# A change to a kernel

A Trainium2 kernel in Tile. Each change is traced through the code before it is run; then its result is given, and at the end why.

## The inputs

From the reference program:

~~~python
D_MODEL = 1024
BATCH = 1
SEQ = 1024
DEPTH = 1
DEC_BATCH = 8
DEC_SEQ = 1
PAST_LEN = 1024
PAGE_SIZE = 128
HEAD_DIM = 64
N_HEADS_A = D_MODEL // 128
N_KV_A = N_HEADS_A // 4
GROUP_A = N_HEADS_A // N_KV_A
CMP_BLK = 32
CMP_STRIDE = 16
SLC_BLK = 64
N_SEL = 16
WINDOW = 512
Q_BLOCK = 128
C_CONV = D_MODEL // 2
CONV_W = 31
N_MEM = 256
N_HEADS_M = 4
D_FF = ((8 * D_MODEL // 3 + 127) // 128) * 128
FFN_CONV_W = 3
ROPE_THETA = 500000.0
ROPE_DIM = HEAD_DIM // 4
EPS = 1e-6
BIG = 1e9
N_ROW_COMP = 4
Q_A_COLS = N_HEADS_A * HEAD_DIM
KV_A_COLS = 3 * 2 * N_KV_A * HEAD_DIM
GATE_A_COLS = 3 * N_HEADS_A
GLU_COLS = 2 * C_CONV
Q_M_COLS = N_HEADS_M * HEAD_DIM
MERGE_COLS = 3 * D_MODEL
IN_COLS = Q_A_COLS + KV_A_COLS + GATE_A_COLS + GLU_COLS + Q_M_COLS + MERGE_COLS
kernel_name = 'nsa_conformer_memory_hybrid_step'
~~~

The reference program's inputs, by name, type and shape:

~~~text
x_prompt: float32 [1, 1024, 1024]
x_sample: float32 [8, 1, 1024]
cache_nsa: float32 [1, 80, 128, 4, 2, 64]
cache_win: float32 [1, 8, 512, 2, 2, 64]
cache_conv: float32 [1, 8, 30, 512]
cache_ffn: float32 [1, 8, 2, 2816]
cache_mem: float32 [1, 8, 256, 2, 4, 64]
page_table: int32 [8, 8]
mem_prompt: float32 [1, 256, 1024]
norm_attn: float32 [1, 1024]
w_in: float32 [1, 1024, 5656]
q_norm: float32 [1, 64]
k_norm: float32 [1, 3, 64]
cmp_pe: float32 [1, 2, 32, 64]
w_cmp: float32 [1, 2, 32, 64, 64]
w_o_nsa: float32 [1, 512, 1024]
conv_w: float32 [1, 31, 512]
conv_b: float32 [1, 512]
conv_ln_g: float32 [1, 512]
conv_ln_b: float32 [1, 512]
w_o_conv: float32 [1, 512, 1024]
norm_mem: float32 [1, 1024]
w_mem_kv: float32 [1, 1024, 512]
mq_norm: float32 [1, 64]
mk_norm: float32 [1, 64]
w_o_mem: float32 [1, 256, 1024]
w_out: float32 [1, 1024, 1024]
norm_ffn: float32 [1, 1024]
w_ffn_up: float32 [1, 1024, 5632]
ffn_conv_w: float32 [1, 3, 2816]
ffn_conv_b: float32 [1, 2816]
w_ffn_down: float32 [1, 2816, 1024]
~~~

## The kernel

This version passes the check below. Parts that the changes do not touch are left out, as marked.

~~~python
# ... lines 1 to 3 stand in the diff
import concourse.tile as tile
from concourse import mybir
F = mybir.dt.float32
R = mybir.dt.float32r
I32 = mybir.dt.int32
AF = mybir.ActivationFunctionType
OP = mybir.AluOpType
AX = mybir.AxisListType
PSUM = bass.MemoryType.PSUM
DRAM = bass.MemoryType.DRAM
T = 1032
TS = 1024
NB = 8
TW = 344
TH = 516
TP_ = 258
# ... lines 20 to 25 left out
for _n, _w in (("na", 8), ("nf", 8), ("nm", 8), ("qg", 1), ("kc", 1), ("ks", 1), ("kw", 1), ("mq", 1), ("mk", 1),
# ... lines 27 to 33 left out
class Op:
    pass
class Plan:
    LAT = {("PE", "ACT"): 200, ("PE", "DVE"): 290, ("ACT", "DVE"): 150, ("ACT", "PE"): 280, ("DVE", "PE"): 260,
# ... lines 38 to 44 stand in the diff
        return hasattr(x, "tensor") and hasattr(x, "ap")
    def box(self, x):
        t, ap, off = x.tensor, x.ap, x.offset
# ... lines 48 to 54 stand in the diff
        return "sbuf", (p, p + ap[0][1], f, f + 1 + sum((n - 1) * abs(s) for s, n in ap[1:])), (start, end, t.name)
    def touch(self, o, name, box, tile, write):
        t = tile if tile else (box[2], box[3], name)
        for part in range(t[0] // 512, (t[1] - 1) // 512 + 1):
            l = self.acc.setdefault((name, part), [])
            for b, q, w, u in l:
                if (write or w) and q is not o:
                    if u[2] == t[2]:
                        hit = b[0] < box[1] and box[0] < b[1] and b[2] < box[3] and box[2] < b[3]
                    else:
                        hit = u[0] < t[1] and t[0] < u[1]
                    if hit:
                        o.deps[q] = o.deps.get(q, False) or (w and not write)
            if write:
                l[:] = [e for e in l if not (box[0] <= e[0][0] and e[0][1] <= box[1] and
                                             (box[2] <= e[3][0] and e[3][1] <= box[3] if e[3][2] != t[2] else
                                              box[2] <= e[0][2] and e[0][3] <= box[3]))]
            l.append((box, o, write, t))
    def record(self, eng, method, f, a, k):
# ... lines 74 to 79 stand in the diff
        if "accum_out" in k:
            outs.append(k["accum_out"])
        if method == "tensor_tensor_reduce":
            outs.append(a[7])
        ins = [x for x in list(a[1:7]) + [v for n, v in k.items() if n not in ("out", "accum_out")] if self.is_ap(x)]
        if "in_offset" in k:
            ins.append(k["in_offset"].ap)
        for x in ins:
            self.touch(o, *self.box(x), False)
# ... lines 89 to 95 stand in the diff
        o.port = self.shared(eng, method, outs, ins)
        o.alts = None
        self.new.append(o)
        return o, outs, ins
    def record_any(self, forms):
        o, outs, ins = self.record(*forms[0])
        o.alts = {}
        for eng, method, f, a, k in forms:
# ... lines 104 to 109 stand in the diff
        self.new.append(o)
    @staticmethod
    def cost(eng, method, a, k, outs, ins):
        def size(x):
# ... lines 114 to 116 left out
        aps = sum(1 for x in ins if size(x) == 1 and n > 1)
        if "dma" in method:
            x = outs[0]
            return (1040.0, 3000) if eng == "POOL" else (max(500.0, math.prod(x.shape) / 89.0), 2000)
        if eng == "PE":
# ... lines 122 to 126 left out
        if eng == "ACT":
            return 0.8333 * n + (50.0 if psum else 92.0) + 95.0 * aps + (93.0 if "accum_out" in k else 0.0), 0
        if eng == "POOL":
# ... lines 130 to 133 left out
    def shared(eng, method, outs, ins):
        if eng == "POOL":
            return "dma" not in method
        if eng != "DVE":
            return False
        big = [x for x in ins if math.prod(x.shape[1:]) > 1 or math.prod(outs[0].shape[1:]) == 1]
        n = sum(1 for x in big if bass.MemoryType.PSUM not in str(x.space))
        return n > 1 or (n == 1 and len(big) == 1 and method in ("tensor_copy", "tensor_scalar") and bass.MemoryType.PSUM not in str(outs[0].space))
    def flush(self):
        users, heaps, n = {}, {}, 0
        self.held = {"DVE": 0.0, "POOL": 0.0}
        for o in self.new:
            o.left = len(o.deps)
            for q in o.deps:
# ... lines 148 to 153 stand in the diff
            for e, l in self.wait.items():
                f = self.free.get(e, 0.0)
                l = [o for o in l if o.alts is None or self.first(e, o)]
                if not l:
                    continue
                t = max(f, min(o.ready[e] for o in l))
                l = [o for o in l if o.ready[e] <= t + SLK[e]]
                o = min(l, key=lambda o: (o.prio, o.n))
                if e in OTHER and self.port(e, o) and self.held[OTHER[e]] > t + 100.0:
                    l = [x for x in l if not self.port(e, x) and max(t, x.ready[e]) + self.ns(e, x) <= self.held[OTHER[e]] + 100.0]
                    if l:
                        o = min(l, key=lambda o: (o.prio, o.n))
# ... lines 166 to 169 left out
            for x in (o.alts or (e,)):
                self.wait[x].remove(o)
            port = self.port(e, o)
            if o.alts:
                o.eng, (o.fn, o.ns, o.lat, o.port) = e, o.alts[e]
            if port and e in OTHER:
                t = max(t, self.held[OTHER[e]])
                self.held[e] = t + o.ns
            self.done.append(o)
            o.end = self.free[e] = t + o.ns
            o.fn()
            n -= 1
            for u in users.pop(o, ()):
# ... lines 183 to 188 stand in the diff
    @staticmethod
    def ns(e, o):
        return o.alts[e][1] if o.alts else o.ns
    def enter(self, o):
        o.ready = {e: max([self.after(q, e, raw) for q, raw in o.deps.items()] or [0.0]) for e in (o.alts or (o.eng,))}
        for e in o.ready:
            self.wait.setdefault(e, []).append(o)
    def finish(self, x, o):
        t = max(self.free.get(x, 0.0), o.ready[x])
        for q in self.wait[x]:
            if q is not o and (q.prio, q.n) < (o.prio, o.n) and q.ready[x] <= t:
                t += self.ns(x, q)
        if x in OTHER and o.alts[x][3]:
            t = max(t, self.held[OTHER[x]])
        t += o.alts[x][1]
        if x == "POOL" and o.alts[x][3]:
            u = max(self.free.get("POOL", 0.0), o.ready[x], self.held["DVE"])
            apart = max(0.0, self.free.get("DVE", 0.0) - u) if self.held["DVE"] < self.free.get("DVE", 0.0) else 0.0
            mine = 0.0
            for q in self.wait.get("DVE", ()):
                if q is not o and q.ready["DVE"] <= u + o.alts[x][1]:
                    if self.port("DVE", q):
                        mine += self.ns("DVE", q)
                    elif not q.alts:
                        apart += self.ns("DVE", q)
            t += PEN * min(mine, max(0.0, o.alts[x][1] - apart))
        return t
    def first(self, e, o):
        end = self.finish(e, o)
        for x in o.alts:
            if x != e and self.finish(x, o) < end:
                return False
        return True
    def after(self, q, e, raw):
        if q.eng == e and not raw:
            return q.end
        return q.end + q.lat + self.LAT.get((q.eng, e), 200)
OTHER = {"DVE": "POOL", "POOL": "DVE"}
PEN = 1.0
class Engine:
    def __init__(self, plan, name, eng):
        self._p, self._n, self._e = plan, name, eng
    def __getattr__(self, method):
        f = getattr(self._e, method)
        if not self._p.on:
            return f
        return lambda *a, **k: self._p.record(self._n, method, f, a, k)
class Arena:
    def __init__(self, nc, words, table):
        self.nc, self.table, self.live, self.count, self.at, self.twin = nc, table, {}, 0, {}, {}
        self.base = -(-nc.sbuf_base // 32) * 32
        nc.alloc_sbuf_tensor("slab", [128, words], F)
    def tensor(self, name, shape, dtype, word):
        self.count += 1
        x = self.nc.alloc_sbuf_tensor_at(f"{name}_{self.count}", list(shape), dtype, offset=self.base + 4 * word).ap()
# ... lines 244 to 249 left out
class Scope:
    def __init__(self, arena, name):
        self.arena, self.name, self.tiles, self.turn = arena, name, {}, {}
        self.at, self.end = arena.table[name]
        self.start = self.at
        for n, x in arena.live.items():
            assert self.end <= x.start or x.end <= self.start, (name, n)
        arena.live[name] = self
    def tile(self, shape, dtype, name, bufs=1):
        l = self.tiles.setdefault(name, [])
        i = self.turn.get(name, -1) + 1
        self.turn[name] = i
        if i < bufs:
            n = math.prod(shape[1:])
            s = self.at
            self.at += -(-n // 8) * 8
            assert self.at <= self.end, (self.name, self.at - self.start)
            x = self.arena.tensor(name, shape, dtype, s)
            l.append(x)
        return l[i % min(bufs, len(l))]
    def close(self):
# ... lines 271 to 280 stand in the diff
        return self.names[name][i % len(self.names[name])]
def drain(g):
    for _ in g:
# ... lines 284 to 306 left out
LAY = {"cp": (0, 1496), "rp": (1496, 6616), "rw": (6616, 8152), "fs": (6616, 8152), "xb": (28792, 37048), "xt": (8152, 24664),
       "x4": (24664, 28792), "wp": (24664, 28792), "x2": (37048, 45304), "us": (45304, 47904), "wx": (47904, 52512),
       "v1": (52512, 53200), "fa": (37048, 42216), "g0a": (8152, 16408), "g0b": (28792, 37048), "g1a": (16408, 28792),
       "g1b": (50464, 52528), "ga": (43240, 45304), "acc": (37048, 43240), "acc0": (45824, 47904), "ra": (45304, 45824),
       "rb": (52528, 53200), "hpool": (8152, 25784), "yp": (8152, 24664),
       **{n: (25784 + a, 25784 + a + b) for n, (a, b) in _REL.items()}}
B4 = {'S': (4, 5, 6), 'PT': (2, 3, 1), 'PV': (7,), 'pj': (0,)}
# ... lines 314 to 320 stand in the diff
def _body(tc, nc, d, top):
    dp = top.enter_context(tc.tile_pool(name="dp", bufs=1, space=DRAM))
    plan = Plan()
    arena = Arena(nc, WORDS, LAY)
    plan.at = arena.at
    bank = Banks(top.enter_context(tc.tile_pool(name="psum", bufs=1, space=PSUM)))
    bank.use(pj=(0, 1), tr=(2, 3), S=(4, 5), nn=(6,), sm=(7,))
    cp, rp, rw = [Scope(arena, n) for n in ("cp", "rp", "rw")]
    act, vec, pool, pe, sp = [Engine(plan, n, e) for n, e in (("ACT", nc.scalar), ("DVE", nc.vector), ("POOL", nc.gpsimd),
                                                              ("PE", nc.tensor), ("SP", nc.sync))]
    ET = mybir.EngineType
    MANUAL = {ET.PE, ET.Activation, ET.DVE, ET.Pool}
    plan.on = True
    def table(name):
        plan.table("ACT", lambda: tc.keep_in_program_order(nc.scalar.preload_act_table_set(name)))
    def hi(e, out, in_, scale=None):
        if e == "a":
            act.activation(out, in_, AF.Copy, scale=1.0 if scale is None else scale)
        elif e == "p":
            pool.tensor_scalar(out, in_, 1.0 if scale is None else scale, 0.0, op0=OP.mult, op1=OP.add)
        elif scale is None:
# ... lines 342 to 346 left out
    def either(*forms):
        plan.record_any([(e._n, m, getattr(e._e, m), a, k) for e, m, a, k in forms])
    def hi_(out, in_, engines="ap"):
        f = {"a": (act, "activation", (out, in_, AF.Copy), dict(scale=1.0)),
# ... lines 351 to 360 left out
    def halves2(z, x, f):
        act.activation(z, f, AF.Copy, scale=V("hs"))
# ... lines 363 to 378 left out
    def add_chunk(ap, n):
        ids = []
        for k0 in range(0, n, 4):
            m = min(4, n - k0)
            ids.append((len(specs), k0, m))
            specs.append((ap[:, k0:k0 + m], m))
        return ids
    LEAD = 3
    ws = {"dma": 0, "split": 0, "engines": E0, "lead": LEAD}
# ... lines 388 to 395 left out
        plan.prio = keep
        wt_tiles[i] = t
    def w_split(i):
# ... lines 399 to 409 left out
        plan.prio = keep
    def w_get(i):
        while ws["split"] < min(i + ws["lead"], len(specs)):
            while ws["dma"] < min(ws["split"] + 3, len(specs)):
                w_dma(ws["dma"])
                ws["dma"] += 1
            w_split(ws["split"])
            ws["split"] += 1
        while ws["dma"] < min(ws["split"] + 3, len(specs)):
            w_dma(ws["dma"])
            ws["dma"] += 1
        assert ws["split"] - i <= 5
        return w_tiles[i]
    def mm3(ps, wh, wl, xh, xl, start, stop, **k):
        pe.matmul(ps, wh, xh, start=start, stop=False, **k)
        pe.matmul(ps, wh, xl, start=False, stop=False, **k)
        pe.matmul(ps, wl, xh, start=False, stop=stop, **k)
    def unit(ids, ps, X, ks):
        c, nth = 0.0, 0
        for (i, k0, n) in ids:
            mine = [k for k in range(k0, k0 + n) if k in ks]
            if not mine:
                continue
            wh, wl = w_get(i)
            for k in mine:
                xh, xl = X(k)
                mm3(ps, wh[:, k - k0], wl[:, k - k0], xh, xl, k == ks[0], k == ks[-1])
# ... lines 437 to 461 left out
    xD = dp.tile([2, 8, 128, TH], F, name="xD")
# ... lines 463 to 471 left out
            return d.wmem[m]
        return d.w_in[{"a": W_A, "b": W_B, "qm": W_QM, "q": W_Q, "kv": W_KV, "gm": W_GM}[s] + m]
    for n in order:
# ... lines 475 to 480 stand in the diff
    vec.memset(nrm, 1.0)
    tiles = [(0, 128), (128, 128), (256, 88)]
    xns = {}
# ... lines 484 to 492 left out
    for _ in range(2):
# ... lines 494 to 512 left out
    def norm_in(t, gain, hh, hl):
        x = xns.pop(t)
        ts = tiles[:3 if t < 3 else 2]
        w = sum(n for _, n in ts)
        for i, (o, n) in enumerate(ts):
            junk = xp_.tile([128, 1024], F, name="junk")
            act.activation(junk[:n], x[:n, i], AF.Square, accum_out=nrm[:n, 3 * t + i, 0:1])
        c = slice(3 * t, 3 * t + len(ts))
        rstd(nrm[:, c, 0], 1.0 / 1024, nrm[:, c, 1], nrm[:, c, 2], len(ts))
        for i, (o, n) in enumerate(ts):
            a = (x[:n, i], x[:n, i], nrm[:n, 3 * t + i, 2:3], 1.0)
            either(*[(e, "tensor_scalar", a, dict(op0=OP.mult, op1=OP.mult)) for e in (pool, vec)])
        for k in range(8):
            tr = bank(("tr", "S")[k % 2])
            for i, (o, n) in enumerate(ts):
                pe.transpose(tr[:, o:o + n], x[:n, i, k * 128:(k + 1) * 128], ident[:n, :n])
            act.activation(hh[:, k], tr[:, :w], AF.Copy, scale=V(gain, k))
# ... lines 530 to 541 left out
    def memory():
        for m in range(4):
# ... lines 544 to 546 left out
            act.activation(z[:, :256], ps[:, :256], AF.Copy)
# ... lines 548 to 562 left out
    G = gp.tile([128, 4, 30 + T], F, name="G")
    CV = [gp.tile([128, T], F, name="CV")] + [G[:, c, 30:30 + T] for c in range(3)]
# ... lines 565 to 568 left out
    def conv(c):
        plan.opt, plan.prio = True, 8e5 + c
        acc = CV[c][:, 0:TS]
# ... lines 572 to 580 left out
        plan.opt, plan.prio = False, None
# ... lines 582 to 592 left out
    def post(n, t, ps):
# ... lines 594 to 633 left out
        if s == "kv":
            o = cf(n)
            act.activation(o[:, tok(t)], ps, AF.Copy)
# ... lines 637 to 647 left out
        if s == "gm":
            o = hpool.tile([128, TW], F, name="gst", bufs=GSB)
            keep, plan.prio = plan.prio, ws.get("prio", 5e5)
            act.activation(o, ps, AF.Copy)
            sp.dma_start(gmD[m, :, tok(t)], o)
            plan.prio = keep
# ... lines 654 to 659 left out
    def project(names, touter=False):
        seq = [(n, t) for t in range(3) for n in names] if touter else [(n, t) for n in names for t in range(3)]
        for n, t in seq:
# ... lines 663 to 668 left out
            if f:
                later.append(f)
# ... lines 671 to 688 left out
    act.activation(gah[:, :, 0:24], gaw, AF.Copy)
    vec.tensor_tensor(gah[:, :, 32:56], gaw, gah[:, :, 0:24].bitcast(F), op=OP.subtract)
    gat = gp2.tile([32, T], F, name="gat")
    for t in range(3):
        ps = bank("pj")
# ... lines 694 to 697 left out
        act.activation(z[0:32], ps[32:64, :TW], AF.Copy)
        vec.tensor_tensor(gat[0:24, tok(t)], ps[0:24, :TW], z[0:24], op=OP.add)
    act.activation(gat[0:24], gat[0:24], AF.Sigmoid)
    sp.dma_start(gaD, gat[0:24])
    table("natural_log_exp_and_others")
    drain(project(["qm0", "qm1"]))
# ... lines 704 to 709 stand in the diff
        K1 = mp.tile([128, 4, 256], R, name="k1m")
        K2 = mp.tile([128, 4, 256], R, name="k2m")
        KD = arena.plain(K2)
# ... lines 713 to 732 left out
        def scores(h, ip):
            S = bank("S")
# ... lines 735 to 748 left out
        def values(h, ip):
            Pm = st.pop((h, ip))
            tr = bank("tr")
            for kt in range(2):
                for a in range(2):
                    pe.transpose(tr[:, (2 * kt + a) * 128:(2 * kt + a + 1) * 128], Pm[:, a, kt * 128:(kt + 1) * 128], ident)
            ph = mp.tile([128, 512], R, name="mph", bufs=2)
            pl = mp.tile([128, 512], R, name="mpl", bufs=2)
            hi("a", ph, tr)
            lo("v", pl, tr, ph)
            yield 450.0
            pv = bank("sm")
            for kt in range(2):
                pe.matmul(pv[:, :256], VM[:, kt, h], ph[:, kt * 256:(kt + 1) * 256], start=(kt == 0), stop=False)
                pe.matmul(pv[:, :256], VM[:, kt, h], pl[:, kt * 256:(kt + 1) * 256], start=False, stop=(kt == 1))
            z = mp.tile([64, 256], F, name="mz", bufs=1)
            act.activation(z, pv[64:128, :256], AF.Copy)
            vec.tensor_tensor(omT[(h % 2) * 64:(h % 2 + 1) * 64, h // 2, ip * 256:(ip + 1) * 256], pv[0:64, :256], z, op=OP.add)
            yield 450.0
        seq = [(h, ip) for h in range(4) for ip in range(4)]
        scores(*seq[0])
        yield 450.0
        for n, (h, ip) in enumerate(seq):
# ... lines 772 to 775 left out
            if n + 1 < len(seq):
# ... lines 777 to 822 left out
    def compress():
        kp = Scope(arena, "kc")
        wch, wcl, rtp = [], [], []
        for c in range(2):
# ... lines 827 to 836 left out
            rtp.append((kp.tile([128, 8, 256], R, name=f"rth{c}"), kp.tile([128, 8, 256], R, name=f"rtl{c}")))
# ... lines 838 to 849 left out
        raw = {}
        def load(b):
            r = kp.tile([128, 8, 256], F, name="raw", bufs=2)
# ... lines 853 to 901 left out
    def decode_prep():
# ... lines 903 to 975 left out
        vec.tensor_tensor(KCF, KCF, sw, op=OP.add)
# ... lines 977 to 1002 left out
        S = bank("S")
# ... lines 1004 to 1052 left out
    def decode():
# ... lines 1054 to 1061 left out
        raw = {}
# ... lines 1063 to 1088 left out
        S = [bank("S"), bank("S"),
# ... lines 1090 to 1136 left out
        P = kp.tile([128, 12, NB, 16], R, name="dP")
# ... lines 1138 to 1160 left out
        for b in range(NB):
            rs, rw, rm = raw.pop((1, b))
# ... lines 1163 to 1169 left out
            for t in range(12):
                pe.matmul(pv[0:16, 0:256], P[:, t, b], vS[:, t].rearrange("p x e -> p (x e)"), start=(t == 0), stop=False)
# ... lines 1172 to 1179 left out
            act.activation(zs, pv[0:16, 0:256].rearrange("p (x e) -> p x e", x=2), AF.Copy)
            act.activation(zm, pm[0:8].rearrange("p (x c e) -> p x c e", x=2, c=2), AF.Copy)
# ... lines 1182 to 1196 left out
    def side():
        page_index()
        plan.opt, plan.prio = True, 9e5
# ... lines 1200 to 1203 left out
        plan.opt, plan.prio = False, None
# ... lines 1205 to 1214 left out
    ws["engines"] = ("a", "v")
    ws["lead"] = LEAD
    def gates(m):
# ... lines 1218 to 1223 stand in the diff
    vec.memset(zero, 0.0)
    mw = q4.tile([128, 640], F, name="mw")
    mc = q4.tile([128, 8, 64], F, name="mc")
# ... lines 1227 to 1230 left out
    bank.use(**B4)
# ... lines 1232 to 1253 left out
    def build_g():
# ... lines 1255 to 1259 left out
        act.activation(GT, tr[:, 0:192].rearrange("p (i c) -> p i c", c=24), AF.Copy)
# ... lines 1261 to 1274 left out
    def unit4(g, i, hp, br):
# ... lines 1276 to 1279 left out
        P = q4.tile([128, 2, 1024 if br == "s" else 704], F, name="P" + br, bufs=2)
        st = q4.tile([128, 24], F, name="st", bufs=6)
        h = 4 * g + 2 * hp
        late = plan.prio
        plan.prio = late - AH
        for hh in range(2):
            q = qs[:, hh, i * 128:(i + 1) * 128]
            pieces = [(0, n)] if n <= 512 else [(0, n - 512), (n - 512, 512)]
            for x, (c, m) in enumerate(pieces):
                S = bank("S")
# ... lines 1290 to 1300 left out
        if br == "w":
            S = bank("S")
# ... lines 1303 to 1310 left out
        ns = 2 if br == "s" else 4
# ... lines 1312 to 1321 left out
        plan.prio = late
# ... lines 1323 to 1328 left out
        for x, grp in enumerate(groups):
# ... lines 1330 to 1334 left out
            for y, kt in enumerate(grp):
                c = 640 if kt == "c" else kt * 128
                for hh in range(2):
                    pe.transpose(tr[:w, (2 * y + hh) * 128:(2 * y + hh + 1) * 128], P[:, hh, c:c + w], ident)
            ng[0] += 1
            if PG[ng[0] % len(PG)] == "p" and w == 128:
                pf = P[:, :, grp[0] * 128:(grp[-1] + 1) * 128].rearrange("p h (y k) -> p y h k", k=128)
# ... lines 1342 to 1356 left out
        if br == "s":
            oT = q4.tile([128, 128], F, name="oT", bufs=OTB)
            z = q4.tile([64, 256], F, name="ez")
            act.activation(z, pv[64:128], AF.Copy)
# ... lines 1361 to 1363 left out
    plan.opt, plan.prio = True, 9e5
    ws["engines"] = W4
    ws["prio"] = FP
    for m in range(GM1, 24):
        gates(m)
    plan.opt, plan.prio = False, None
# ... lines 1370 to 1382 left out
    p0 = plan.count + 1000.0
    for n, (g, i, hp, br) in enumerate(keys4):
        if (i, br) == (ORD[3], "w"):
            plan.prio = p0 + n + BP
            if hp == 0:
                build_q(g, 1)
            elif g == 0:
                build_q(1, 0)
        if (g, i, hp, br) == (1, ORD[0], 0, "w"):
            plan.prio = p0 + n - 6.0
            build_k(1, 1)
            build_k(1, 0)
        plan.prio = p0 + n
# ... lines 1396 to 1401 stand in the diff
    oM = [e1.tile([128, 2, T], R, name=f"oM{x}") for x in range(2)]
    oN = [e1.tile([128, 4, T], R, name=f"oN{x}") for x in range(2)]
    for x, (X, src_) in enumerate([((oC[0][:, c], oC[1][:, c]), cnD[c]) for c in range(4)] +
# ... lines 1405 to 1416 left out
    ws.pop("prio")
    hpool.close()
    bank.use(pj=(0, 1, 2, 3, 4, 5), ss=(6, 7))
# ... lines 1420 to 1431 left out
    for n, (m, (br, X, k0, ks)) in enumerate(seq5):
# ... lines 1433 to 1436 left out
        for t in range(3):
            ps = pj()
            drain(unit(wo_ids[m], ps[:, :TW], lambda k: (X[0][:, k - k0, tok(t)], X[1][:, k - k0, tok(t)]), ks))
# ... lines 1440 to 1443 left out
            else:
# ... lines 1445 to 1447 left out
                pool.tensor_tensor(yf, yf, z, op=OP.add)
                if br == 0:
                    hi("a", Y[0][:, m, tok(t)], yf)
# ... lines 1451 to 1456 stand in the diff
        for q in range(2):
            sp.dma_start(X2[h][:, 4 * q:4 * q + 4], d.xT[h, :, 4 * q:4 * q + 4])
    table("natural_log_exp_and_others")
    pieces = [slice(x * TP_, (x + 1) * TP_) for x in range(2)]
    XB = {n: [xb.tile([128, 4, TH], R, name=f"B{n}{x}") for x in "hl"] for n in "12"}
    defer = []
    def split(X, z, n):
        split_(X[0][n], X[1][n], z)
    def ffn_rstd(ss):
        y0 = wp.tile([128, TH], F, name="y0_")
        ty = wp.tile([128, TH], F, name="ty_")
        for x in range(2):
            rstd(ss[x][:, :TP_], 1.0 / 1024, y0[:, pieces[x]], ty[:, pieces[x]], TP_)
# ... lines 1470 to 1480 left out
    for h in range(2):
        ss = [bank("ss") for x in range(2)]
        for m in range(8):
            for x in range(2):
                ps = pj()
                cols = slice(h * TH + x * TP_, h * TH + (x + 1) * TP_)
                drain(unit(wout_ids[h][m], ps[:, :TP_], lambda k: (Y[0][:, k, cols], Y[1][:, k, cols]), range(8)))
                run_defer()
                z = X2[h][:, m, pieces[x]]
                vec.tensor_tensor(z, z, ps[:, :TP_], op=OP.add)
                sq = wp.tile([128, TP_], F, name="sq_", bufs=3)
                sh = wp.tile([128, TP_], R, name="sqh_", bufs=3)
                sl = wp.tile([128, TP_], R, name="sql_", bufs=3)
# ... lines 1494 to 1496 left out
                def sums(m=m, ss=ss[x], sh=sh, sl=sl):
                    pe.matmul(ss[:, :TP_], ones, sh, start=(m == 0), stop=False)
                    pe.matmul(ss[:, :TP_], ones, sl, start=False, stop=(m == 7))
                defer.append(sums)
            sp.dma_start(xD[h, m], X2[h][:, m])
            if h:
                act.activation(X2[1][:, m], X2[1][:, m], AF.Copy, scale=V("nf", m))
# ... lines 1504 to 1508 left out
        if h == 0:
            ty0 = ffn_rstd(ss)
            for k in range(8):
                def one(k=k):
                    split(XB["12"[k // 4]], ffn_z(0, k, ty0), (slice(None), k % 4))
# ... lines 1514 to 1519 stand in the diff
    t2_ = arena.tensor("t2", [128, 4, TH], F, arena.at[XB["3"][1].tensor.name][0])
    uS = [us.tile([128, 2 + T], F, name=f"uS{i}") for i in range(2)]
    ty1 = ffn_rstd(ss)
    wst = {"raw": 0, "prep": 0, "slot": 0}
    raws, slot = {}, {}
    s1t = [wx.tile([128, 512], F, name="s1"), us.tile([128, 512], F, name="s1")]
    rawt = [wx.tile([128, 1024], F, name=f"raw{i}") for i in range(4)]
    NU = 22
# ... lines 1528 to 1536 stand in the diff
            c0, nc_ = dgroups[u[1]]
            t = rawt[n % 2][:, :nc_ * 256].rearrange("p (c m) -> p c m", m=256)
            sp.dma_start(t, d.wdn[u[2]][:, c0:c0 + nc_])
            k = nc_ // 2
            raws[n] = {(i, j): t[:, j * k:(j + 1) * k, i * 128:(i + 1) * 128] for i in range(2) for j in range(2)}
            return
        raws[n] = {}
        for i in range(2):
            t = rawt[(2 * n + i) % 4].rearrange("p (c m) -> p c m", m=128)
            sp.dma_start(t, d.wup[(22 if u[0] == "v" else 0) + 2 * u[1] + i])
            for j in range(2):
                raws[n][i, j] = t[:, 4 * j:4 * j + 4]
    def add(out, x, y, op):
        two_(out, x, y, op)
    def w_prep(j):
        n, p = seq[j]
        if n not in raws:
            raw_load(n)
        r = raws[n]
        k = r[0, 0].shape[1]
        s1 = (s1t[n % 2] if n < NU else s1t[0][:, n % 2 * 256:])[:, :k * 128].rearrange("p (c m) -> p c m", m=128)
        if p == "6":
# ... lines 1559 to 1567 stand in the diff
        if units[n][0] == "d":
            i = wst["slot"]
            wst["slot"] += 1
            i, q = i // 2, i % 2 * 2
        else:
            i, q = wst["slot"] // 2, 0
            wst["slot"] += 2
        if i not in slot:
            slot[i] = [rp.tile([128, 4, 128], R, name=nm, bufs=5) for nm in ("wh", "wl")]
# ... lines 1577 to 1582 stand in the diff
            w_prep(wst["prep"])
            wst["prep"] += 1
# ... lines 1585 to 1600 stand in the diff
    sp.dma_start(FS, d.cffn)
    v11 = v1.tile([128, TH], F, name="v11")
    vS = {(0, 0): v11, (0, 1): fs.tile([128, TH], F, name="v12")}
    gA = {}
# ... lines 1605 to 1620 left out
    def up_product(j):
        n, p = seq[j]
        kind, pr = units[n]
        for x, ps in product(j, XB, UPL):
            def out(i, h):
                if kind == "u":
                    return uS[i][:, 2 + h * TH + x * TP_:2 + h * TH + (x + 1) * TP_]
                return vS[i, h][:, pieces[x]]
            if p in "167":
                act.activation(out(*{"1": (0, 0), "6": (0, 1), "7": (1, 1)}[p]), ps, AF.Copy)
            elif p in "235":
                o = out(*{"2": (0, 0), "3": (0, 1), "5": (1, 1)}[p])
                vec.tensor_tensor(o, o, ps, op=OP.add)
            elif kind == "u":
                act.activation(out(1, 0), ps, AF.Copy)
# ... lines 1636 to 1640 left out
        if kind == "v":
            for q, i, h in (("3", 0, 0), ("3", 0, 1), ("5", 1, 1)):
                if p == q:
                    a = gA[2 * pr + i][:, h * TH:(h + 1) * TH]
# ... lines 1645 to 1654 left out
    def norm1(p):
        for k in range(4):
            t2, a, b = t2_[:, k], Z1[:, k], Z1[:, k + 4]
            if p == 0:
                two_(a, a, ty1, OP.mult)
                two_(t2, a, Z0[:, k], OP.add)
                split(XB["6"], t2, A_ + (k,))
            elif p == 1:
                split(XB["7"], a, A_ + (k,))
                two_(b, b, ty1, OP.mult)
            elif p == 2:
                sub(Z0[:, k + 4], Z0[:, k + 4], t2)
                split(XB["4"], Z0[:, k + 4], A_ + (k,))
# ... lines 1668 to 1670 left out
            else:
                split(XB["3"], b, A_ + (k,))
# ... lines 1673 to 1675 left out
    XB["4"] = [x4.tile([128, 4, TH], R, name=f"B4{x}") for x in "hl"]
    late = {(1, "1"): 1, (0, "6"): 2, (1, "6"): 3, (0, "7"): 4}
    table("gelu_apprx_tanh_and_others")
    def g_load(g, part):
        c0, n = dgroups[g]
        k = n // 2
        sp.dma_start((rB if part else rA)[:, :k], gD[c0 + part * k:c0 + (part + 1) * k].rearrange("c p t -> p c t"))
    nup = 7 * NU
    for j in range(nup):
# ... lines 1685 to 1689 left out
        if seq[j] in late:
            norm1(late[seq[j]])
        if seq[j] == (0, "7"):
            xs.close()
            fa = Scope(arena, "fa")
            vS[1, 1] = fa.tile([128, TH], F, name="v22")
# ... lines 1696 to 1700 left out
    S_ = {n: Scope(arena, n) for n in ("g0a", "g0b", "g1a", "g1b", "fs", "acc", "acc0", "ra", "rb")}
    rB = S_["g0b"].tile([128, 2, T], F, name="rB")
    tmp = S_["fs"].tile([128, 2, TH], F, name="tmp")
    acc = [S_["acc0"].tile([128, T], F, name=f"acc{m}") for m in range(2)] + [S_["acc"].tile([128, T], F, name=f"acc{m}") for m in range(2, 8)]
    xr = [S_[n].tile([128, TH], F, name="xr") for n in ("ra", "rb")]
    GB = [{}, {}]
    for p, sc_ in zip("1267453", ("g0b", "g0b", "g0b", "g0a", "g0a", "g0a", "g0a")):
        GB[0][p] = [S_[sc_].tile([128, 2, TH], R, name=f"G{p}{x}") for x in "hl"]
    for p, sc_ in zip("1267453", ("g1a",) * 6 + ("g1b",)):
        GB[1][p] = [S_[sc_].tile([128, 2, TH], R, name=f"G{p}{x}") for x in "hl"]
    def g_prep(g):
        k = dgroups[g][1] // 2
        z = {(i, h): (rA, rB)[i][:, :k, h * TH:(h + 1) * TH] for i in range(2) for h in range(2)}
        n_ = (slice(None), slice(0, k))
        t_ = tmp[:, :k]
        X = GB[g % 2]
# ... lines 1717 to 1724 left out
        ad_(t_, z[0, 1], z[0, 0], OP.add)
        sp_("6", t_)
# ... lines 1727 to 1729 left out
        ad_(z[1, 0], z[1, 0], t_, OP.subtract)
        sp_("4", z[1, 0])
        yield
        ad_(z[0, 0], z[1, 1], t_, OP.subtract)
        sp_("5", z[0, 0])
        yield
        sp_("3", z[1, 1])
        yield
# ... lines 1738 to 1765 stand in the diff
                sp.dma_start(x_, xD[h, m])
                two_(acc[m][:, h * TH:(h + 1) * TH], acc[m][:, h * TH:(h + 1) * TH], x_, OP.add)
            if g == len(dgroups) - 1:
                for m in range(2 * p, 2 * p + 2):
                    for h in range(2):
                        y = slice(h * TH, (h + 1) * TH)
                        sp.dma_start(d.o_y[:, m, y], acc[m][:, y])
    plan.on = False
    with tc.manual_schedule(engines=MANUAL):
        plan.flush()
# ... lines 1776 to 1780 left out
def _constants():
    import numpy as np
# ... lines 1783 to 1785 left out
    def rope(pos):
        ang = pos.astype(f)[None, :] * inv[:, None]
        C = np.ones((64, len(pos)), f)
        S = np.zeros((64, len(pos)), f)
        C[0:8] = C[8:16] = np.cos(ang)
        S[0:8] = -np.sin(ang)
        S[8:16] = np.sin(ang)
        return C, S
    C, S = rope(np.concatenate([np.arange(1024), np.full(8, 1024)]))
    c["ropeC"], c["ropeS"] = np.concatenate([C, C]), np.concatenate([S, S])
    end = np.arange(64) * 16 + 31
    C, S = rope(end)
    c["rc"] = np.ascontiguousarray(np.stack([C, S], 1))
# ... lines 1799 to 1805 left out
    c["mc"] = np.where((end[None, None, :] <= q) & (np.arange(64) < 63)[None, None, :], f(0), big)
# ... lines 1807 to 1817 left out
def _pack(x):
    import numpy as np
    A = np.ascontiguousarray
    x = {k: np.asarray(v) for k, v in x.items()}
    o = dict(_constants())
    def chunked(w, cols):
        k = w.shape[0] // 128
        return A(w.reshape(k, 128, cols // 128, 128).transpose(2, 1, 0, 3))
    tokens = np.concatenate([x["x_prompt"][0], x["x_sample"][:, 0]], 0)
    o["xT"] = A(tokens.T.reshape(8, 128, 2, TH).transpose(2, 1, 0, 3))
    o["xN"] = A(tokens)
    o["memN"] = x["mem_prompt"][0]
    w = x["w_in"][0]
    o["wga"] = A(w[:, 1280:1304].reshape(8, 128, 24).transpose(1, 0, 2))
# ... lines 1832 to 1879 left out
def _unpack(r):
    import numpy as np
    A = np.ascontiguousarray
# ... lines 1883 to 1902 left out
        setattr(d, n, nc.dram_tensor(n, shape, F, kind="ExternalOutput").ap())
# ... lines 1904 to 1912 left out
~~~

## The check

Each version is built for the chip and then run in the instruction-level simulator with its race detector on. The run must end, and the outputs must be finite and agree with the reference within bounds. A version can fail by a data race, a semaphore race, a deadlock, NaN or inf, wrong values, a read of memory that it has not written, or a refusal by the build. The simulator fills memory that was never written with NaN and refuses most reads of bytes that still belong to an earlier tile. Tile gives a tile its slot at its first write; tiles of one tag take their slots in the order in which the code first writes them, while other ready work may be reordered; a deadlock over slots is found when the kernel is built.

## Change 1, to the kernel above

~~~diff
--- before.py
+++ after.py
@@ -1,3 +1,4 @@
+import bisect
 import math
 from contextlib import ExitStack
 import concourse.bass as bass
@@ -38,7 +39,7 @@
            ("DVE", "ACT"): 180, ("POOL", "PE"): 240, ("ACT", "ACT"): 150, ("DVE", "DVE"): 125, ("POOL", "POOL"): 100,
            ("PE", "PE"): 0}
     def __init__(self):
-        self.on, self.opt, self.prio, self.count = False, False, None, 0
+        self.on, self.opt, self.prio, self.count, self.edf = False, False, None, 0, False
         self.acc, self.new, self.wait, self.free, self.done = {}, [], {}, {}, []
     @staticmethod
     def is_ap(x):
@@ -48,7 +49,8 @@
         if bass.MemoryType.DRAM in str(x.space):
             return t.name, (0, 1, off, off + 1 + sum((n - 1) * abs(s) for s, n in ap)), None
         if t.name not in self.at:
-            return t.name, (0, 128, 0, 512), None
+            f = off % ap[0][0]
+            return t.name, (0, 128, f // 512 * 512, (f + sum((n - 1) * abs(s) for s, n in ap[1:])) // 512 * 512 + 512), None
         s0 = ap[0][0]
         start, end = self.at[t.name]
         p, f = off // s0, start + off % s0
@@ -74,6 +76,7 @@
         o = Op()
         o.eng, o.fn, o.n, o.opt = eng, (lambda: f(*a, **k)), self.count, self.opt
         o.prio = self.count if self.prio is None else self.prio
+        o.edf = self.edf and not self.opt
         self.count += 1
         o.deps = {}
         outs = [a[0] if a else k["out"]]
@@ -89,7 +92,8 @@
         for x in outs:
             self.touch(o, *self.box(x), True)
         if eng == "PE":
-            self.touch(o, "group " + a[0].tensor.name, (0, 1, 0, 1), None, k.get("start", True))
+            name, b, _ = self.box(a[0])
+            self.touch(o, "group " + name, b, None, k.get("start", True))
         if method == "activation" and a[2] not in (AF.Copy, AF.Square):
             self.touch(o, "table", (0, 1, 0, 1), None, False)
         o.ns, o.lat = self.cost(eng, method, a, k, outs, ins)
@@ -104,6 +108,7 @@
             o.alts[eng] = ((lambda f=f, a=a, k=k: f(*a, **k)),) + self.cost(eng, method, a, k, outs, ins) + (self.shared(eng, method, outs, ins),)
     def table(self, eng, fn):
         o = Op()
+        o.edf = False
         o.eng, o.fn, o.n, o.opt, o.prio, o.deps, o.ns, o.lat, o.alts, o.port = eng, fn, self.count, False, self.count, {}, 1300.0, 0, None, False
         self.count += 1
         self.touch(o, "table", (0, 1, 0, 1), None, True)
@@ -148,6 +153,7 @@
                 users.setdefault(q, []).append(o)
             if not o.left:
                 self.enter(o)
+        self.deadlines(users)
         n = len(self.new)
         while n:
             best = None
@@ -183,6 +189,34 @@
                 u.left -= 1
                 if not u.left:
                     self.enter(u)
+    def deadlines(self, users):
+        t = 0.0
+        for o in sorted((o for o in self.new if o.eng == "PE" and not o.opt), key=lambda o: (o.prio, o.n)):
+            o.due = t
+            t += o.ns
+        end = t + 20000.0
+        for o in reversed(self.new):
+            ns = min(a[1] for a in o.alts.values()) if o.alts else o.ns
+            lat = max(a[2] for a in o.alts.values()) if o.alts else o.lat
+            d = getattr(o, "due", end)
+            for u in users.get(o, ()):
+                raw = u.deps[o]
+                if u.eng == o.eng and not raw:
+                    d = min(d, u.due - ns)
+                else:
+                    d = min(d, u.due - lat - self.LAT.get((o.eng, u.eng), 200) - ns)
+            o.due = d
+        ks, ts, t = [], [], 0.0
+        for o in sorted((o for o in self.new if o.eng == "PE" and not o.opt), key=lambda o: (o.prio, o.n)):
+            t += o.ns
+            ks.append(o.prio)
+            ts.append(t)
+        for o in self.new:
+            if o.edf:
+                o.prio = o.due
+            else:
+                i = bisect.bisect_left(ks, o.prio)
+                o.prio = ts[i] if i < len(ks) else end + o.prio
     @staticmethod
     def port(e, o):
         return o.alts[e][3] if o.alts else o.port
@@ -271,10 +305,13 @@
         del self.arena.live[self.name]
 class Banks:
     def __init__(self, pool):
-        self.all = [pool.tile([128, 512], F, name=f"bank{i}") for i in range(8)]
+        self.pairs = [pool.tile([128, 2, 512], F, name=f"bank{i}") for i in range(4)]
+        self.all = [self.pairs[i // 2][:, i % 2] for i in range(8)]
         self.turn = {}
     def use(self, **names):
         self.names = {k: [self.all[i] for i in v] for k, v in names.items()}
+    def use_pairs(self, **names):
+        self.names = {k: [self.pairs[i] for i in v] for k, v in names.items()}
     def __call__(self, name):
         i = self.turn.get(name, -1) + 1
         self.turn[name] = i
@@ -314,7 +351,9 @@
 FP, GSB, OTB, CVP = 0.0, 3, 4, 8e5
 AH, BP = 2.5, 4.0
 SLK = {'PE': 30.0, 'ACT': 30.0, 'DVE': 30.0, 'POOL': 30.0, 'SP': 60.0}
+EDF = 0
 GP = (2, 5, 8, 11, 14, 17, 20)
+PAIR = [(int(x[1]), x[0]) for x in "10 11 20 60 61 50 21 70 71 30 40 51 41 31".split()]
 HE, LE, UPL, DNL = "ap", "vp", 3, 8
 ORD = (7, 6, 5, 4, 3, 2, 1, 0)
 RB, RW, TB, VB, KH = 3, 3, 2, 2, 'p'
@@ -475,6 +514,7 @@
         chunks[n] = add_chunk(src(n), 8)
     wo_ids = [add_chunk(d.wo[m], 10) for m in range(8)]
     wout_ids = [[add_chunk(d.wout[m], 8) for m in range(8)] for _ in range(2)]
+    plan.edf = EDF <= 0
     mh = xp_.tile([128, 8, 256], R, name="mh")
     ml = xp_.tile([128, 8, 256], R, name="ml")
     nrm = xp_.tile([128, 12, 3], F, name="nrm")
@@ -704,6 +744,7 @@
     drain(project(["q0", "q1", "q2", "q3", "kv2", "kv4", "kv0", "kv1", "kv3", "kv5"]))
     flush()
     gp2.close()
+    plan.edf = EDF <= 1
     oS = cp.tile([128, NB, 8], F, name="oS")
     mp = Scope(arena, "mp")
     def mem_attention():
@@ -1218,6 +1259,7 @@
         drain(project(["gm%d" % m]))
     drain(side())
     bp.close()
+    plan.edf = EDF <= 2
     oD = dp.tile([4, 128, T], F, name="oD")
     q4 = Scope(arena, "q4")
     zero = q4.tile([128, 1], F, name="zero")
@@ -1396,6 +1438,7 @@
         unit4(g, i, hp, br)
     plan.prio = None
     q4.close()
+    plan.edf = EDF <= 3
     e1, ep = Scope(arena, "e1"), Scope(arena, "ep")
     table("sigmoid_and_others")
     oC = [e1.tile([128, 4, T], R, name=f"oC{x}") for x in range(2)]
@@ -1451,6 +1494,7 @@
                     lo("v", Y[1][:, m, tok(t)], yf, Y[0][:, m, tok(t)])
     gp5.close()
     e1.close()
+    plan.edf = EDF <= 4
     xs, wp, xb, us, wx, v1 = [Scope(arena, n) for n in ("x2", "wp", "xb", "us", "wx", "v1")]
     X2 = [xs.tile([128, 8, TH], F, name=f"x2{h}") for h in range(2)]
     for h in range(2):
@@ -1514,6 +1558,7 @@
                 norm0.append(one)
     yp.close()
     rw.close()
+    plan.edf = EDF <= 5
     xt = Scope(arena, "xt")
     for n in "6753":
         XB[n] = [xt.tile([128, 4, TH], R, name=f"B{n}{x}") for x in "hl"]
@@ -1528,9 +1573,10 @@
     units = [("u", p) if v == 0 else ("v", p) for p in range(11) for v in range(2)]
     dgroups = [(0, 4), (4, 4), (8, 4), (12, 4), (16, 4), (20, 2)]
     units += [("d", j, p) for j in range(len(dgroups)) for p in range(4)]
-    PR, PD = "1267453", "1265734"
+    PR = "1267453"
     seq = [(n, p) for n in range(2) for p in "12"] + [(0, "6"), (1, "6")] + [(n, p) for n in range(2) for p in PR[3:]]
-    seq += [(n, p) for n in range(2, len(units)) for p in (PR if n < NU else PD)]
+    seq += [(n, p) for n in range(2, NU) for p in PR]
+    seq += [(n + i, p) for n in range(NU, len(units), 2) for i, p in PAIR]
     def raw_load(n):
         u = units[n]
         if u[0] == "d":
@@ -1559,9 +1605,10 @@
             add(s1, r[1, 0], r[1, 1], OP.add)
             add(r[1, 0], r[0, 0], r[1, 0], OP.subtract)
             add(r[0, 0], s1, r[0, 0], OP.subtract)
-        elif p == ("7" if n < NU else "5"):
-            if n + 1 < len(units) and n + 1 not in raws:
-                raw_load(n + 1)
+        elif p == "7" and n < NU:
+            for ahead in (n + 1,) if n < NU - 1 else (n + 1, n + 2):
+                if ahead not in raws:
+                    raw_load(ahead)
         elif p == "3":
             add(r[0, 1], r[0, 1], r[0, 0], OP.subtract)
         src_ = {"1": r[0, 0], "2": r[0, 1], "6": r[0, 0], "5": s1, "3": r[0, 1], "7": r[1, 0], "4": r[1, 1]}[p]
@@ -1577,6 +1624,8 @@
         h, l = [x[:, q:q + k] for x in slot[i]]
         split_(h, l, src_)
         w_tiles["s", j] = (h, l)
+        if n >= NU and p == "43"[n % 2] and n + 2 < len(units):
+            raw_load(n + 2)
     def product(j, B, lead):
         n, p = seq[j]
         while wst["prep"] < min(j + lead + 1, len(seq)):
@@ -1585,16 +1634,19 @@
         wh, wl = w_tiles.pop(("s", j))
         k = wh.shape[1]
         if p == "1":
-            bk[n] = {b: [bank(b) for _ in range(2)] for b in "ABC"}
+            bk[n] = {b: bank(b) for b in "ABC"}
         ps = bk[n][{"1": "A", "6": "A", "7": "A", "4": "A", "5": "B", "3": "B", "2": "C"}[p]]
         for x in range(2):
-            o = ps[x][:, :TP_]
+            o = ps[:, x, :TP_]
             for y in range(k):
                 mm3(o, wh[:, y], wl[:, y], B[p][0][:, y, pieces[x]], B[p][1][:, y, pieces[x]],
                     y == 0 and p in "152", y == k - 1 and p in "432", skip_group_check=p != "2")
-            yield x, o
+            if units[n][0] != "d":
+                yield x, o
+            elif x:
+                yield 2, ps[:, :, :TP_]
     bk = {}
-    bank.use(A=(0, 1, 2, 3), B=(4, 5), C=(6, 7))
+    bank.use_pairs(A=(0, 1), B=(2,), C=(3,))
     fs = Scope(arena, "fs")
     FS = fs.tile([128, 22, NB, 3], F, name="FS")
     UO = fs.tile([128, 22, 2], F, name="UO")
@@ -1738,28 +1790,32 @@
     g_load(0, 1)
     drain(g_prep(0))
     j = nup
+    written = set()
     for g in range(len(dgroups)):
         if g + 1 < len(dgroups):
             g_load(g + 1, 0)
             g_load(g + 1, 1)
         ahead = g_prep(g + 1) if g + 1 < len(dgroups) else iter(())
-        for p in range(4):
-            for q in range(7):
-                if p * 7 + q in GP:
-                    next(ahead, None)
-                P = seq[j][1]
-                for x, ps in product(j, {q: [v[:, :dgroups[g][1] // 2] for v in w] for q, w in GB[g % 2].items()}, DNL):
-                    def o(i, h):
-                        return acc[2 * p + i][:, h * TH + x * TP_:h * TH + (x + 1) * TP_]
-                    t_ = {"1": ((0, 0),), "2": ((0, 0),), "6": ((0, 1),), "7": ((1, 1),), "4": ((1, 0),), "5": ((1, 1),), "3": ((0, 1),)}[P]
-                    for i, h in t_:
-                        if g == 0 and P in "1654":
-                            act.activation(o(i, h), ps, AF.Copy)
-                        else:
-                            vec.tensor_tensor(o(i, h), o(i, h), ps, op=OP.add)
-                j += 1
-            if p == 3:
+        left = {p: 7 for p in range(4)}
+        for i28 in range(28):
+            if i28 in GP:
+                next(ahead, None)
+            n, P = seq[j]
+            p = units[n][2]
+            for _, ps in product(j, {q: [v[:, :dgroups[g][1] // 2] for v in w] for q, w in GB[g % 2].items()}, DNL):
+                i, h = {"1": (0, 0), "2": (0, 0), "6": (0, 1), "7": (1, 1), "4": (1, 0), "5": (1, 1), "3": (0, 1)}[P]
+                o = acc[2 * p + i][:, h * TH:(h + 1) * TH].rearrange("p (x t) -> p x t", x=2)
+                if (p, i, h) not in written:
+                    written.add((p, i, h))
+                    act.activation(o, ps, AF.Copy)
+                else:
+                    vec.tensor_tensor(o, o, ps, op=OP.add)
+            j += 1
+            left[p] -= 1
+            if i28 == 26:
                 drain(ahead)
+            if left[p]:
+                continue
             if 0 < g < 5:
                 m, h = 2 * p + (g - 1) // 2, (g - 1) % 2
                 x_ = xr[p % 2]
~~~

### Trace

1. The hunks in the diff's order.
   - `import bisect`; `Plan.__init__` gains `edf`.
   - `box` gives PSUM operands a bank-sized range; it used to give one fixed range per tile.
   - `record` and `table` set `o.edf`; the "group" key uses the new box.
   - `flush` calls the new `deadlines(users)`, which rewrites `o.prio`.
   - `Banks` holds four tiles [128, 2, 512]; `all[i]` is half of one; `use_pairs` is new.
   - `EDF = 0`, `PAIR` and several `plan.edf = EDF <= k` lines.
   - `PD` goes; the down products are issued in interleaved pairs of units.
   - `w_prep` loads raw weights at other points.
   - `product` uses pair tiles and yields one two-bank view for down units.
   - The last loop is rewritten around `i28`, `left` and `written`.

2. PSUM space and shapes. Four tiles of 2*512*4 = 4096 bytes make 16 KiB per partition, which is all eight 2 KiB banks, as before. `self.pairs[i // 2][:, i % 2]` is a [128, 512] view with partition step 1024, so bank 5 is pair 2, half 1. The names used earlier, such as `S=(4, 5)`, still get separate banks. The names are distinct and nothing is reallocated, so no slot wait arises.

3. Does the new `box` cover every byte touched? For bank 5, `ap[0][0]` is 1024, and a view starting at partition 64 has offset 64*1024+512, so `f` = 512. With 258 columns, the end is (512+257)//512*512+512 = 1024, giving [512, 1024). For `ps[:, :, :TP_]`, `f` = 0 and the sum is 512+257 = 769, giving [0, 1024). `touch` puts the two-bank read in parts 0 and 1, and a matmul to half 1 in part 1, where the equal names compare boxes and hit. A half-bank write does not remove the wider read entry, which costs only a redundant edge. The tracking is complete.

4. The "group" key now uses `name, b, _ = self.box(a[0])`, three values from a PSUM box. A start is a write there and a continuation a read, per bank. The ordinary output write also orders every pair of matmuls on one bank. This closes.

5. Does `deadlines` read an unset field? `self.new` is in record order and dependencies point to earlier records, so the reversed pass gives every user `u.due` before `o`. `alts` entries are `(fn,) + cost + (port,)`, so `a[1]` is ns and `a[2]` is latency. `record_any` gets its Op from `record`, hence `edf` is present; `table` sets it itself. `bisect_left` works on `ks` built from a sorted list, and an index past the end takes `end + o.prio`. The `wait` lists filled before the call are scanned with `min(l, key=...)`, so changed priorities break no heap order.

6. Can the new priorities reorder anything illegally? An Op enters only when `u.left` reaches zero, and `left` counts tracked dependencies. Priority chooses among ready work only. Activation tables stay ordered by the "table" touches, and memory by boxes. Emission remains a topological order, so no cycle comes from it.

7. The order of the products. `PAIR` gives unit 0 the order 1,2,6,5,7,3,4 and unit 1 the order 1,6,2,7,5,4,3. In each, A sees 1,6,7,4 and B sees 5,3, as the start set "152" and stop set "432" need. Could the two units clash on a bank? `A=(0, 1)` alternates, one pair tile per unit. B is used by unit 0 at positions 5 and 9, then by unit 1 at 11 and 13. C is used at 2 and 6. No two open accumulations share a bank, which matters because the Trainium skill (PSUM) says a first matmul clears the bits of the whole 2 KiB bank. Halves x = 0 and 1 are separate banks, too.

8. The weight preparation works in place. "1" must precede "6", which overwrites `r[0, 0]`; "2" must precede "3", which overwrites `r[0, 1]`; "5", "7" and "3" must follow "6". Unit 1 in 1,6,2,7,5,4,3 satisfies all of them. Does interleaving overwrite `s1`? For n >= 22 it is `s1t[0][:, n % 2 * 256:]`, with k*128 at most 256, and the two units have opposite parity. Closed.

9. Raw loads. At n=21, p "7", units 22 and 23 go to `rawt[0]` and `rawt[1]`. Unit 20 used those, with all seven of its preparations already recorded; unit 21 sits in `rawt[2]` and `rawt[3]`. Middle: unit 22 loads 24 after its "4" split, its last product; unit 23 loads 25 after its "3", also last. Last: 44 and 45 fail `n + 2 < len(units)` = 46. Every unit is loaded before its first prep, and the DMA's write after the split's read is recorded.

10. Slots. Down products take half of a `wh`/`wl` tile each, five tiles deep, so ten halves. `DNL` = 8 prepares j..j+8, nine halves; the write for j+8 reuses the half of j-2, whose product is already recorded. `w_tiles["s", j]` is keyed by the sequence index, so the interleaving loses no entry.

11. The down evacuation. `o` is a [128, 516] slice rearranged to [128, 2, 258], and `ps[:, :, :TP_]` is [128, 2, 258] with step 512. ACT reads PSUM, and VectorE has one PSUM and one SBUF input, which PSUM's rules allow. May one instruction span banks? The Trainium skill (Advanced Engine Details) states that trn2 can read multiple PSUM banks with a single instruction. Matmuls still write one bank each, 258 columns.

12. Is every accumulator element written before it is added to? In g = 0, unit 0 first meets (0,0) at "1", (0,1) at "6", (1,1) at "5", (1,0) at "4"; unit 1 meets (1,1) at "7" first. `written` makes exactly the first one a Copy, and keys include `p`, so all 16 quarter pairs are covered. In g > 0 all are adds. The sum has the same terms as before.

13. The end of each group. `left[p]` reaches zero at position 10 for the even unit and 13 for the odd. The residual add and `o_y` store therefore follow all seven contributions. `drain(ahead)` at `i28 == 26` finishes g_prep(g+1) before the next group's product; it writes `GB[(g + 1) % 2]`, last read in g-1. `p` is read from `units[n][2]`, so the indices of `xr` and `acc` match.

14. Up products: the earlier per-x yield remains under `units[n][0] != "d"`, and the start sequence for n = 0, 1 uses A alternately, with B and C in succession. `ss` was banks 6 and 7, now pair 3, so C's first start waits on its reads through the same boxes.

15. Weighing. No step found a lost dependency, a bad shape or an unwritten read. The riskiest new access is the two-bank read between accumulating matmuls; it is closed by the box end `// 512 * 512 + 512` and the parts loop in `touch`. What remains is a hidden use of a bank object, or a hazard the old order hid. The forecast is a pass.

Verdict before the run: it passes the check (chance of passing: 84 in 100).

### Result

The version passed the check. It also gave the right result on a Trainium2 chip.

## Why change 1 passed

A near version read memory that it had not written, or went out of bounds:

~~~text
RuntimeError: Attempt to read data for sbuf tensor raw2_283_357 (id: 289) accessed memory that's potentially conflicting with
  - G3h_337_411 (line 277, 
~~~

From that version to this one:

~~~diff
--- before.py
+++ after.py
@@ -1582,5 +1582,5 @@
         if u[0] == "d":
             c0, nc_ = dgroups[u[1]]
-            t = rawt[n % 4][:, :nc_ * 256].rearrange("p (c m) -> p c m", m=256)
+            t = rawt[n % 2][:, :nc_ * 256].rearrange("p (c m) -> p c m", m=256)
             sp.dma_start(t, d.wdn[u[2]][:, c0:c0 + nc_])
             k = nc_ // 2
@@ -1606,8 +1606,8 @@
             add(r[1, 0], r[0, 0], r[1, 0], OP.subtract)
             add(r[0, 0], s1, r[0, 0], OP.subtract)
-        elif p == ("7" if n < NU else "5"):
-            ahead = n + 1 if n < NU - 1 else n + 2
-            if ahead < len(units) and ahead not in raws:
-                raw_load(ahead)
+        elif p == "7" and n < NU:
+            for ahead in (n + 1,) if n < NU - 1 else (n + 1, n + 2):
+                if ahead not in raws:
+                    raw_load(ahead)
         elif p == "3":
             add(r[0, 1], r[0, 1], r[0, 0], OP.subtract)
@@ -1625,4 +1625,6 @@
         split_(h, l, src_)
         w_tiles["s", j] = (h, l)
+        if n >= NU and p == "43"[n % 2] and n + 2 < len(units):
+            raw_load(n + 2)
     def product(j, B, lead):
         n, p = seq[j]
~~~

The weakest place is the down-projection raw buffers. `wx` starts at word 47904. After `s1` (512 words), `raw0` and `raw1` fill 48416 to 50464, and `raw2` and `raw3` fill 50464 to 52512. `g1b` is (50464, 52528), and `GB[1]["3"]` (`G3h`, `G3l`) lies there. So from the first `g_prep(1)`, only `raw0` and `raw1` remain free for the down units.

`rawt[n % 2]` keeps to those two. Two interleaved units have opposite parity, and unit n+2 is loaded only after unit n's last preparation, through `p == "43"[n % 2]`. Units 22 and 23 are loaded at unit 21's "7", when unit 20's seven preparations are recorded.

The near version used `rawt[n % 4]`, so units 22, 26, 30 took `raw2`. The message names that pair: `raw2_283_357` read while the bytes conflict with `G3h_337_411`. Which unit's read it was is not printed; unit 26 or a later one is likely, since unit 22's preparations are recorded early in group 0. `touch` orders accesses by address, but ordering does not give one word two owners. The deciding rule is the code's word ranges; the message confirms them.

With two slots, the load points had to move too, which the other two hunks do.

The trace in hindsight. Step 9 decided it: units 22 and 23 in `rawt[0]` and `rawt[1]`, each reloaded only after its unit's last preparation. It recounts correctly, 44 and 45 failing against 46 units included. It did not ask who else owns `raw2` and `raw3`, though the overlap with `g1b` follows from `LAY` and the tile sizes, so the real risk was closed only in part. Step 15 instead named the two-bank read as riskiest. Step 13 on `g_prep` rests partly on left-out lines. The passing run and the chip result settle the doubt about two-bank reads and the new priorities for this schedule only.

To carry over. When a change alters how many fixed-address buffers are in use or when they are loaded, add up their word ranges and compare them with every scope that is later laid over the same words.
